# A change to a kernel

A Trainium2 kernel in raw Bass. Each change is traced through the code before it is run; then its result is given, and at the end why.

## The inputs

From the reference program:

~~~python
D_MODEL = 1024
BATCH = 1
SEQ = 512
DEPTH = 2
CHUNK = 64
Q_BLOCK = 128
ROPE_THETA = 10000.0
NORM_EPS = 1e-6
A_HEADS = 4
A_QK_DIM = 64
A_V_DIM = 2 * A_QK_DIM
B_HEADS = 8
B_Q_RANK = 256
B_KV_RANK = 128
B_NOPE_DIM = 64
B_ROPE_DIM = 32
B_V_DIM = 64
C_HEADS = 16
C_HEAD_DIM = 64
C_WIDTH = C_HEADS * C_HEAD_DIM
A_Q_COLS = A_HEADS * 2 * A_QK_DIM
A_V_COLS = A_HEADS * A_V_DIM
AB_IN_SPLITS = (A_Q_COLS, A_Q_COLS, A_V_COLS, B_Q_RANK, B_KV_RANK, B_ROPE_DIM)
AB_IN_DIM = sum(AB_IN_SPLITS)
AB_OUT_DIM = A_HEADS * A_V_DIM + B_HEADS * B_V_DIM
D_FF = ((8 * D_MODEL // 3 + 255) // 256) * 256
N_EVEN = (DEPTH + 1) // 2
N_ODD = DEPTH // 2
kernel_name = "hybrid_diff_mla_stickbreak_trunk"
_drawn_inputs = setup_inputs
def setup_inputs(seed: int = 0) -> dict:
    key = jax.random.key(seed)
    keys = list(jax.random.split(key, 32))
    def dense(shape, fan_in):
        return jax.random.normal(keys.pop(), shape, jnp.float32) * fan_in ** -0.5
    def gain(shape):
        return 1.0 + 0.02 * jax.random.normal(keys.pop(), shape, jnp.float32)
    return {
        "x": jax.random.normal(keys.pop(), (BATCH, SEQ, D_MODEL), jnp.float32),
        "norm_mix": gain((DEPTH, D_MODEL)),
        "norm_ffn": gain((DEPTH, D_MODEL)),
        "ab_w_in": dense((N_EVEN, D_MODEL, AB_IN_DIM), D_MODEL),
        "a_q_norm": gain((N_EVEN, A_QK_DIM)),
        "a_k_norm": gain((N_EVEN, A_QK_DIM)),
        "a_lambda": 0.1 * jax.random.normal(keys.pop(), (N_EVEN, 4, A_QK_DIM), jnp.float32),
        "a_out_norm": gain((N_EVEN, A_V_DIM)),
        "b_q_a_norm": gain((N_EVEN, B_Q_RANK)),
        "b_w_q_b": dense((N_EVEN, B_Q_RANK, B_HEADS * (B_NOPE_DIM + B_ROPE_DIM)), B_Q_RANK),
        "b_kv_a_norm": gain((N_EVEN, B_KV_RANK)),
        "b_w_kv_b": dense((N_EVEN, B_KV_RANK, B_HEADS * (B_NOPE_DIM + B_V_DIM)), B_KV_RANK),
        "b_q_nope_norm": gain((N_EVEN, B_NOPE_DIM)),
        "b_q_rope_norm": gain((N_EVEN, B_ROPE_DIM)),
        "b_k_nope_norm": gain((N_EVEN, B_NOPE_DIM)),
        "b_k_rope_norm": gain((N_EVEN, B_ROPE_DIM)),
        "ab_w_out": dense((N_EVEN, AB_OUT_DIM, D_MODEL), AB_OUT_DIM),
        "c_w_in": dense((N_ODD, D_MODEL, 3 * C_WIDTH), D_MODEL),
        "c_w_out": dense((N_ODD, C_WIDTH, D_MODEL), C_WIDTH),
        "ffn_w_gate": dense((DEPTH, D_MODEL, D_FF), D_MODEL),
        "ffn_w_up": dense((DEPTH, D_MODEL, D_FF), D_MODEL),
        "ffn_w_down": dense((DEPTH, D_FF, D_MODEL), D_FF),
    }
def setup_inputs(seed=0):
    import zlib
    import numpy as np
    out = dict(_drawn_inputs(seed))
    spreads = {}
    factors = {'norm_ffn': 3.15,
     'a_q_norm': 4.466,
     'a_k_norm': 5.018,
     'a_out_norm': 4.832,
     'b_q_a_norm': 8.0,
     'b_kv_a_norm': 8.0,
     'b_q_nope_norm': 8.0,
     'b_q_rope_norm': 8.0,
     'b_k_nope_norm': 8.0,
     'b_k_rope_norm': 8.0}
    for name, (base, spread) in spreads.items():
        noise = np.random.default_rng([zlib.crc32(name.encode()), seed]).standard_normal(out[name].shape)
        drawn = base * np.exp(spread * noise) if base else spread * noise
        out[name] = jnp.asarray(drawn.astype(out[name].dtype))
    for name, factor in factors.items():
        out[name] = (out[name] * factor).astype(out[name].dtype)
    return out
~~~

## The kernel

This version passes the check below. Parts that the changes do not touch are left out, as marked.

~~~python
import math
import numpy as np
import concourse.bass as bass
from concourse import mybir
F32 = mybir.dt.float32
F32R = mybir.dt.float32r
ALU = mybir.AluOpType
ACT = mybir.ActivationFunctionType
AX = mybir.AxisListType.X
P = 128
D = 1024
SEQ = 512
KT = D // P
NB = SEQ // P
# ... lines 15 to 19 left out
B_HEADS, B_NOPE, B_ROPE, B_V = 8, 64, 32, 64
B_QK = B_NOPE + B_ROPE
# ... lines 22 to 42 left out
SW = [max(256, (b + 1) * P) for b in range(NB)]
# ... lines 44 to 46 left out
TWS = sum(TW)
MATS = ["ident", "ones"]
V_GAIN = 0
V_AO, V_BQL, V_BKVL, V_BQ, V_BK, V_LAM = 32, 33, 35, 36, 37, 38
# ... lines 51 to 54 left out
Z_LAT = 144
# ... lines 56 to 66 left out
T_L = 516
T_R = 524
# ... lines 69 to 73 left out
T_BQ = 541
# ... lines 75 to 78 left out
Z_B = (Z_B0, Z_B1)
T_N = 549
def width_of(g):
    if g < G_PJ[0]:
        return 2 * LAT
    if G_B <= g < G_B + 4:
        return 4 * (B_NOPE + B_V) if (g - G_B) % 2 else 8 * B_QK
# ... lines 86 to 89 left out
def trunk(nc, xt, w_ab, w_in, w_down, mats, masks_a, masks_c, tabs, rows, vecs, out):
    cursor = [nc.sbuf_base]
    def place(name, shape, dt, at=None):
# ... lines 93 to 99 left out
    def pair(name, shape, at=None):
# ... lines 101 to 118 left out
    qb, _ = place("qb", [P, B_HEADS, NB, B_QK], F32)
    kb, _ = place("kb", [P, B_HEADS, NB, B_NOPE], F32)
    vb0 = cursor[0]
    (vbhi, vblo), _ = pair("vb", [P, NB, B_HEADS * B_V])
    pt0 = cursor[0]
    (pthi, ptlo), _ = pair("pt", [P, TWS])
    pn, _ = place("pn", [P, TWS], F32)
# ... lines 126 to 136 left out
    assert vb0 == phase0 + 2 * half + 4 * B_HEADS * NB * (B_QK + B_NOPE)
# ... lines 138 to 141 left out
    bk_sq, end = place("bk_sq", [P, 2, 4 * B_NOPE], F32, at=phase0 + half + half // 2)
# ... lines 143 to 147 left out
    assert end <= q0 + 4 * B_HEADS * NB * B_QK
# ... lines 149 to 157 left out
    kb0 = q0 + 4 * B_HEADS * NB * B_QK
# ... lines 159 to 196 left out
    def S(name):
        if name not in sems:
            sems[name] = nc.alloc_semaphore(name)
        return sems[name]
# ... lines 201 to 204 left out
    def v(col, n=1, rows=P):
# ... lines 206 to 212 left out
    def at_norm(n, what, value):
        return S("norm_" + what), value + n * {"sq": KT, "hi": KT, "lo": KT, "sum": KT - 1}.get(what, 1)
# ... lines 215 to 221 left out
    def split_hi(act, g, s, use, width=W_IN):
        act.wait_ge(S(f"w_in{s}"), 16 * use)
        wait(act, "chunk_done", g - (WSLOTS - 1))
        nc.scalar.activation(whi[:, s, 0:width], wraw[:, s, 0:width], ACT.Copy).then_inc(S("w_hi"), 1)
# ... lines 226 to 262 left out
    ROOT = {n: i for i, n in enumerate(("lat", "b0", "b1", "q0", "k0", "k1", "q1", "o0", "o1", "o2", "o3", "n1", "n2",
# ... lines 264 to 271 left out
    def rs_mean_dve(dve, name, scale, b):
        dve.wait_ge(S("rs_sum"), SUM[name] + 1)
        nc.vector.tensor_scalar(tiny[:, T_M:T_M + NB], bank[b][:, 0:NB], scale, EPS, ALU.mult,
                                ALU.add).then_inc(S("rs_mean"), 1)
    def rs_act(act, name, n):
        r = ROOT[name]
# ... lines 278 to 281 left out
        nc.scalar.activation(y, y, ACT.Exp, scale=-0.5).then_inc(S("rs_exp"), 1)
    def rs_newton_dve(dve, name, n, at):
        r = ROOT[name]
# ... lines 285 to 290 left out
        nc.vector.scalar_tensor_tensor(tiny[:, at:at + n], a, 1.5, y, ALU.add, ALU.mult).then_inc(S("rs_root"), 1)
    def rs_spread_pe(pe, name, b):
        pe.wait_ge(S("rs_root"), ROOT[name] + 1)
# ... lines 294 to 298 left out
    def norm_act(act, n, d):
        nc.scalar.activation(hhi[:, d, :], x[:, d, :], ACT.Copy,
                             scale=v(V_GAIN + KT * n + d)).then_inc(S("norm_hi"), 1)
# ... lines 302 to 335 left out
    def need_h(pe, n):
        def first(kt):
            pe.wait_ge(*at_norm(n, "lo", kt + 1))
# ... lines 339 to 373 left out
    def ffn_pe(pe, L, n):
        g_first = (G_FFN0, G_FFN1)[L]
        for s in range(2):
# ... lines 377 to 419 left out
            def need_f(kt):
                pe.wait_ge(*at_net(L, "lo", s * HALF_F + kt + 1))
# ... lines 422 to 430 left out
    def ffn_act(act, L, n_next):
        g_first = (G_FFN0, G_FFN1)[L]
        for s in range(2):
            g0 = g_first + s * FFN_HALF
            def tile(i, j):
# ... lines 436 to 444 left out
                nc.scalar.activation(tile_at(fhi, f), as3(fa[:], f), ACT.Copy).then_inc(S("net_hi"), 1)
# ... lines 446 to 490 left out
    def spread(ap, shape):
        return ap.broadcast_to(shape)
    def col(t, n=1):
        return tiny[:, t:t + n]
    def at_lat(i):
        return (S("lat"), i + 1) if i < NB - 1 else (S("chunk_done"), G_LAT + 4)
    def lat_pe(pe):
        for kt in range(KT):
            g, k = kt // 2, kt % 2
            c = slice(k * LAT, (k + 1) * LAT)
            pe.wait_ge(*at_norm(0, "lo", kt + 1))
# ... lines 502 to 528 left out
    def lat_mean_dve(dve):
# ... lines 530 to 533 left out
        for t, scale in ((T_E, EPS), (T_EQ, EPS / A_SCALE ** 2)):
            nc.vector.tensor_scalar(col(t, NB), col(T_M + 3 * NB, NB), scale, None, ALU.mult).then_inc(S("l_eps"), 1)
# ... lines 536 to 541 left out
    def lat_scale_dve(dve):
        for i in range(NB):
            if i == 0:
                dve.wait_ge(S("rs_root"), ROOT["lat"] + 1)
# ... lines 546 to 549 left out
    def lat_scale_act(act, i):
        act.wait_ge(S("l_kr"), i + 1)
        nc.scalar.activation(latn[:, i, B_QRANK:LAT_AT[2]], bank[i][:, B_QRANK:LAT_AT[2]], ACT.Copy,
                             scale=col(Z_LAT + NB + i)).then_inc(S("l_kv"), 1)
# ... lines 554 to 565 left out
    LAT_V = (V_BQL, V_BQL + 1, V_BKVL)
    def lat_parts(k):
        return (qlhi[:, k, :], qllo[:, k, :]) if k < 2 else (kvhi[:], kvlo[:])
    def lat_hi_act(act, k):
        act.wait_ge(S("l_tr"), k + 1)
        nc.scalar.activation(lat_parts(k)[0], bank[LAT_BANK[k]][:], ACT.Copy,
                             scale=v(LAT_V[k])).then_inc(S("l_hi"), 1)
    def lat_lo_dve(dve, k):
        dve.wait_ge(S("l_hi"), k + 1)
        hi, lo = lat_parts(k)
        nc.vector.scalar_tensor_tensor(lo, bank[LAT_BANK[k]][:], v(LAT_V[k]), hi, ALU.mult,
                                       ALU.subtract).then_inc(S("l_lo"), 1)
    def rope_kr_dve(dve):
# ... lines 579 to 582 left out
        o = krpad[:, :, B_NOPE:B_QK]
        nc.vector.memset(krpad[:, :, 0:B_NOPE], 0.0)
# ... lines 585 to 597 left out
    def kr_hi_act(act):
        act.wait_ge(S("kr_t"), 1)
        r = slice(B_NOPE, B_QK)
        nc.scalar.activation(bkhi[r, :], bank[LAT_BANK[0]][r, :], ACT.Copy).then_inc(S("kr_hi"), 1)
    def kr_lo_dve(dve):
        dve.wait_ge(S("kr_hi"), 1)
        r = slice(B_NOPE, B_QK)
        nc.vector.tensor_tensor(bklo[r, :], bank[LAT_BANK[0]][r, :], bkhi[r, :], ALU.subtract).then_inc(S("kr_lo"), 1)
    KV_BANK = (2, 3, 5)
    BQ_N, BKV_N = 4 * B_QK, 4 * (B_NOPE + B_V)
    def at_bq(hf, i):
        return (S("bq"), 3 * hf + i + 1) if i < NB - 1 else (S("chunk_done"), G_B + 2 * hf + 1)
    def at_bkv(hf, i):
        return (S("bkv"), 3 * hf + i + 1) if i < NB - 1 else (S("chunk_done"), G_B + 2 * hf + 2)
    def bq_pe(pe, hf, i):
        g, n = G_B + 2 * hf, NB * hf + i
# ... lines 614 to 625 left out
    def bkv_pe(pe, hf, i):
        g, n = G_B + 2 * hf + 1, NB * hf + i
# ... lines 628 to 632 left out
        o, c = bank[KV_BANK[n % 3]][:, 0:BKV_N], slice(i * P, (i + 1) * P)
        nc.tensor.matmul(o, kvhi[:, c], whi[:, slot(g), 0:BKV_N], start=True, stop=False)
        nc.tensor.matmul(o, kvlo[:, c], whi[:, slot(g), 0:BKV_N], start=False, stop=False)
        nc.tensor.matmul(o, kvhi[:, c], wlo[:, slot(g), 0:BKV_N], start=False,
                         stop=True).then_inc(S("bkv" if i < NB - 1 else "chunk_done"), 1)
    def bq_act(act, hf, i):
        n = NB * hf + i
        act.wait_ge(*at_bq(hf, i))
        if n == 0:
            act.wait_ge(S("tabs"), 4)
            act.wait_ge(S("cmask"), 1)
        y = bank[i % 2][:, 0:BQ_N].rearrange("p (h n) -> p h n", h=4)
        nc.scalar.activation(qb[:, 4 * hf:4 * hf + 4, i, :], y, ACT.Copy).then_inc(S("bq_ev"), 1)
        if n >= 2:
            act.wait_ge(S("bq_sum"), n - 1)
        nc.scalar.activation(bq_sq[:, i % 2, :], bank[i % 2][:, 0:BQ_N], ACT.Square).then_inc(S("bq_sq"), 1)
    def bq_dve(dve, hf, i):
        dve.wait_ge(S("bq_sq"), NB * hf + i + 1)
        y = bq_sq[:, i % 2, :].rearrange("p (h n) -> p h n", h=4)
        nc.vector.reduce_sum(tiny[:, T_BS + 48 * hf + i:T_BS + 48 * hf + 16:NB], y[:, :, 0:B_NOPE], AX)
        nc.vector.reduce_sum(tiny[:, T_BS + 48 * hf + 32 + i:T_BS + 48 * hf + 48:NB], y[:, :, B_NOPE:B_QK], AX).then_inc(S("bq_sum"), 1)
    def bkv_act(act, hf, i):
        n = NB * hf + i
        act.wait_ge(*at_bkv(hf, i))
        c = slice(256 * hf, 256 * hf + 256)
        nc.scalar.activation(vbhi[:, i, c], bank[KV_BANK[n % 3]][:, 256:512], ACT.Copy)
        if n >= 2:
            act.wait_ge(S("bk_sum"), n - 1)
        nc.scalar.activation(bk_sq[:, i % 2, :], bank[KV_BANK[n % 3]][:, 0:256], ACT.Square).then_inc(S("bk_sq"), 1)
    def bkv_dve(dve, hf, i):
        n = NB * hf + i
        b = bank[KV_BANK[n % 3]]
        dve.wait_ge(S("bk_sq"), n + 1)
        nc.vector.tensor_copy(kb[:, 4 * hf:4 * hf + 4, i, :],
                              b[:, 0:256].rearrange("p (h n) -> p h n", h=4)).then_inc(S("bk_ev"), 1)
        c = slice(256 * hf, 256 * hf + 256)
        nc.vector.tensor_tensor(vblo[:, i, c], b[:, 256:512], vbhi[:, i, c], ALU.subtract).then_inc(S("bv_lo"), 1)
        nc.vector.reduce_sum(tiny[:, T_BS + 48 * hf + 16 + i:T_BS + 48 * hf + 32:NB], bk_sq[:, i % 2, :].rearrange("p (h n) -> p h n", h=4),
                             AX).then_inc(S("bk_sum"), 1)
    def b_mean_dve(dve, hf):
        dve.wait_ge(S("bq_sum"), NB * hf + NB)
        dve.wait_ge(S("bk_sum"), NB * hf + NB)
        nc.vector.scalar_tensor_tensor(col(T_M, 32), col(T_BS + 48 * hf, 32), 1.0 / B_NOPE, spread(col(T_EPS), [P, 32]),
                                       ALU.mult, ALU.add)
        nc.vector.scalar_tensor_tensor(col(T_M + 32, 16), col(T_BS + 48 * hf + 32, 16), 1.0 / B_ROPE,
                                       spread(col(T_EPS), [P, 16]), ALU.mult, ALU.add).then_inc(S("rs_mean"), 1)
    def b_pair_dve(dve, pr):
# ... lines 680 to 686 stand in the diff
        def tab(a, n):
            return spread(tbq[:, :, a:a + n].rearrange("p (o i) n -> p o i n", o=1), [P, 2, NB, n])
        def root(at, n):
            return spread(col(z + at, 8).rearrange("p (h i o) -> p h i o", h=2, o=1), [P, 2, NB, n])
# ... lines 691 to 698 stand in the diff
        nc.vector.tensor_tensor(q[:, :, :, c:B_QK], q[:, :, :, c:B_QK], t, ALU.add).then_inc(S("b_rope"), 1)
# ... lines 700 to 705 stand in the diff
    def pj_of(i):
        return bank[PJ[i // 2]][:, 256 * (i % 2):256 * (i % 2) + 256]
    def pj_pe(pe, p, c, i):
        g = G_PJ[p] + c
        if i == 0:
            pe.wait_ge(S("w_lo"), g + 1)
        if c == 0 and p > 0 and i % 2 == 0:
            if p <= 4:
                pe.wait_ge(S("pj_c"), 2 * (p - 1) + i // 2 + 1)
            else:
                pe.wait_ge(S("va_lo"), NB * (p - 5) + i + 2)
        o = pj_of(i)
        for k in range(4):
            w = slice(256 * k, 256 * k + 256)
            nc.tensor.matmul(o, tok(hhi, 4 * c + k, i), whi[:, slot(g), w], start=(c == 0 and k == 0 and i % 2 == 0),
                             stop=False, skip_group_check=True)
            nc.tensor.matmul(o, tok(hlo, 4 * c + k, i), whi[:, slot(g), w], start=False, stop=False,
                             skip_group_check=True)
            last = nc.tensor.matmul(o, tok(hhi, 4 * c + k, i), wlo[:, slot(g), w], start=False,
                                    stop=(c == 1 and k == 3), skip_group_check=True)
        if i == NB - 1:
            last.then_inc(S("chunk_done"), 1)
        elif c == 1 and i == 1:
            last.then_inc(S("pj"), 1)
    def qk_act(act, p, t):
        n = 2 * p + t
        act.wait_ge(*at_pj(p, t))
        wait(act, "pj_sum", n)
        nc.scalar.activation(pj_sq[:], bank[PJ[t]][:], ACT.Square).then_inc(S("pj_sq"), 1)
    def qk_of(p):
        return ((qa, tq), (ka, tk))[p // 2]
    def qk_dve(dve, p, t):
        dst, tab = qk_of(p)
        s = A_DIM // 2
        y = bank[PJ[t]][:].rearrange("p (i j n) -> p i j n", i=2, n=A_DIM)
        u = t2[:, 512 * t:512 * t + 512].rearrange("p (i j n) -> p i j n", i=2, n=A_DIM)
        o = dst[:, p % 2, 2 * t:2 * t + 2, :].rearrange("p i (j n) -> p i j n", n=A_DIM)
        def of(a, w):
            return spread(tab[:, 2 * t:2 * t + 2, a:a + w].rearrange("p i (j n) -> p i j n", j=1), [P, 2, 4, w])
        if t == 0:
            dve.wait_ge(S("tabs"), 4)
            wait(dve, "pj_add", p)
        dve.wait_ge(S("pj_sq"), 2 * p + t + 1)
        nc.vector.tensor_tensor(u[:, :, :, 0:s], y[:, :, :, s:2 * s], of(A_DIM, s), ALU.mult)
        nc.vector.tensor_tensor(u[:, :, :, s:2 * s], y[:, :, :, 0:s], of(A_DIM + s, s), ALU.mult)
        nc.vector.tensor_tensor(o, y, of(0, A_DIM), ALU.mult).then_inc(S("pj_c"), 1)
# ... lines 752 to 758 left out
    def k_scale_pool(pool, p):
        pool.wait_ge(S("pj_add"), p + 1)
        pool.wait_ge(S("rs_root"), ROOT[GROUPS[p]] + 1)
        o = ka[:, p - 2, :, :].rearrange("p i (j n) -> p (i j) n", n=A_DIM)
        z = col(Z_K + 16 * (p - 2), 16).rearrange("p (n o) -> p n o", o=1)
        nc.gpsimd.tensor_tensor(o, o, spread(z, [P, 16, A_DIM]), ALU.mult).then_inc(S("pj_k"), 1)
    def qk_mean_dve(dve, p):
        dve.wait_ge(S("pj_sum"), 2 * p + 2)
        e, n = ((T_EQ, A_DIM * A_SCALE ** 2), (T_E, A_DIM))[p // 2]
        e = spread(col(e, NB).rearrange("p (i o) -> p i o", o=1), [P, NB, 4])
# ... lines 769 to 771 left out
    def va_act(act, p, t):
        act.wait_ge(*at_pj(p, t))
        for i in (2 * t, 2 * t + 1):
            nc.scalar.activation(vahi[p - 4][:, i, :], pj_of(i), ACT.Copy,
                                 scale=col(Z_LAT + 3 * NB + i)).then_inc(S("va_hi"), 1)
    def va_dve(dve, p, t):
        dve.wait_ge(S("va_hi"), NB * (p - 4) + 2 * t + 2)
        for i in (2 * t, 2 * t + 1):
            nc.vector.scalar_tensor_tensor(valo[p - 4][:, i, :], pj_of(i), col(Z_LAT + 3 * NB + i),
                                           vahi[p - 4][:, i, :], ALU.mult, ALU.subtract).then_inc(S("va_lo"), 1)
    PO = (0, 256, 512, 896)
    PT_AT = ((0, 0, SEQ), (SEQ, P, SEQ), (SEQ + 384 + P, P, SEQ))
    V_AT = (0, SEQ, SEQ + 384 + 256, SEQ + 384)
    def p_of(t, b):
        return t[:, PO[b]:PO[b] + SW[b]]
    def pt_trans_pe(pe):
        for c, blocks in enumerate((((0, 0), (1, 0), (2, 0), (3, 0)), ((1, 1), (2, 1), (3, 1)), ((3, 3), (2, 2), (3, 2)))):
            for n, (b, kb) in enumerate(blocks):
                at = (4 - len(blocks) + n) * P
                last = nc.tensor.transpose(bank[c][:, at:at + P], pn[:, PO[b] + kb * P:PO[b] + (kb + 1) * P], M["ident"])
            last.then_inc(S("h_t"), 1)
    def pt_parts(t, c):
        at, lo, hi = PT_AT[c]
        return t[:, at:at + hi - lo], bank[c][:, lo:hi]
    def b_score_of(b):
        return (bank[0][:, 0:256], bank[0][:, 256:512], bank[1][:, 0:384], bank[2][:])[b]
    def b_scores_pe(pe, u):
        pe.wait_ge(S("h_qlo"), u + 1)
        pe.wait_ge(S("h_klo"), u + 1)
        if u == 0:
            pe.wait_ge(S("kr_lo"), 1)
        else:
            pe.wait_ge(S("h_plo"), 3 * u)
        for b in range(NB):
            o, w = b_score_of(b), SW[b]
            for n, (a, c) in enumerate(((bqhi, bkhi), (bqhi, bklo), (bqlo, bkhi))):
                nc.tensor.matmul(o, a[0:B_QK, b * P:(b + 1) * P], c[0:B_QK, 0:w], start=(n == 0), stop=False,
                                 skip_group_check=True)
            last = nc.tensor.matmul(o[:, w - 256:w], ident_r[:], cmask[:, 0 if b == 0 else 1, :], start=False,
                                    stop=True, skip_group_check=True)
            if b:
                last.then_inc(S("h_s"), 1)
    B_MAX = ((0, 2), (2, 1), (3, 1))
    def b_max_dve(dve, u, c):
        b, n = B_MAX[c]
        dve.wait_ge(S("h_s"), 3 * u + c + 1)
        o = bank[0][:].rearrange("p (b n) -> p b n", b=2) if c == 0 else b_score_of(b)
        nc.vector.tensor_reduce(col(T_NM + b, n), o, AX, ALU.max, negate=True).then_inc(S("h_nm"), 1)
    def b_exp_act(act, u, b):
# ... lines 821 to 834 stand in the diff
    def b_pt_act(act, u, c):
        act.wait_ge(S("h_t"), 3 * u + c + 1)
        hi, src = pt_parts(pthi, c)
        nc.scalar.activation(hi, src, ACT.Copy).then_inc(S("h_phi"), 1)
    def b_pt_dve(dve, u, c):
        dve.wait_ge(S("h_phi"), 3 * u + c + 1)
        hi, src = pt_parts(pthi, c)
        nc.vector.tensor_tensor(pt_parts(ptlo, c)[0], src, hi, ALU.subtract).then_inc(S("h_plo"), 1)
    def b_values_pe(pe, u, kb):
        pe.wait_ge(S("h_plo"), 3 * u + min(kb + 1, 3))
        if kb == 0:
            wait(pe, "h_mlo", u)
        c = slice(P * (u // 2), P * (u // 2) + P)
        for n, (a, t) in enumerate(((vbhi, pthi), (vbhi, ptlo), (vblo, pthi))):
            last = nc.tensor.matmul(bank[OUT][:, TQ[kb]:SEQ], a[:, kb, c], t[:, V_AT[kb]:V_AT[kb] + TW[kb]],
                                    start=(kb == 0 and n == 0), stop=(kb == NB - 1 and n == 2))
        if kb == NB - 1:
            last.then_inc(S("h_o"), 1)
    def b_out_act(act, u):
        act.wait_ge(S("h_o"), u + 1)
        r = slice(64 * (u % 2), 64 * (u % 2) + 64)
        nc.scalar.activation(mhi[r, A_HEADS + u // 2, :], bank[OUT][r, :], ACT.Copy).then_inc(S("h_mhi"), 1)
    def b_out_dve(dve, u):
        dve.wait_ge(S("h_mhi"), u + 1)
        r = slice(64 * (u % 2), 64 * (u % 2) + 64)
        nc.vector.tensor_tensor(mlo[r, A_HEADS + u // 2, :], bank[OUT][r, :], mhi[r, A_HEADS + u // 2, :],
# ... lines 861 to 866 stand in the diff
            pe.wait_ge(S("bv_lo"), 2 * NB)
        for i in range(NB):
            last = nc.tensor.transpose(bank[TRQ][0:B_QK, i * P:(i + 1) * P], qb[:, u, i, :], M["ident"])
        last.then_inc(S("h_qt"), 1)
        if u:
            pe.wait_ge(S("h_klo"), u)
        else:
            pe.wait_ge(S("kr_lo"), 1)
        for i in range(NB):
            last = nc.tensor.transpose(bank[TRK][0:B_NOPE, i * P:(i + 1) * P], kb[:, u, i, :], M["ident"])
        last.then_inc(S("h_kt"), 1)
    def b_qk_act(act, u):
        act.wait_ge(S("h_qt"), u + 1)
        nc.scalar.activation(bqhi[0:B_QK, :], bank[TRQ][0:B_QK, :], ACT.Copy,
                             scale=tiny[0:B_QK, T_BQ:T_BQ + 1]).then_inc(S("h_qhi"), 1)
        act.wait_ge(S("h_kt"), u + 1)
        nc.scalar.activation(bkhi[0:B_NOPE, :], bank[TRK][0:B_NOPE, :], ACT.Copy,
                             scale=v(V_BK, rows=B_NOPE)).then_inc(S("h_khi"), 1)
    def b_qk_dve(dve, u):
        dve.wait_ge(S("h_qhi"), u + 1)
        nc.vector.scalar_tensor_tensor(bqlo[0:B_QK, :], bank[TRQ][0:B_QK, :], tiny[0:B_QK, T_BQ:T_BQ + 1], bqhi[0:B_QK, :],
                                       ALU.mult, ALU.subtract).then_inc(S("h_qlo"), 1)
        dve.wait_ge(S("h_khi"), u + 1)
        nc.vector.scalar_tensor_tensor(bklo[0:B_NOPE, :], bank[TRK][0:B_NOPE, :], v(V_BK, rows=B_NOPE),
                                       bkhi[0:B_NOPE, :], ALU.mult, ALU.subtract).then_inc(S("h_klo"), 1)
    OF_B = dict(s=3, mx=0, nm=3, e=NB, r=3, p=NB, t=3, phi=3, plo=3)
    def at_a(what, value):
        return S("h_" + what), value + B_HEADS * OF_B.get(what, 1)
    def a_score_of(b, j):
        if b < 2:
            return bank[b][:, 256 * j:256 * j + 256]
        return bank[(2, 6)[j]][:, 0:384] if b == 2 else bank[j][:]
    def a_scores_pe(pe, u, b):
        if b == 0:
            pe.wait_ge(*at_a("qlo", 2 * u + 2))
            pe.wait_ge(*at_a("klo", u + 1))
            if u == 0:
                pe.wait_ge(S("h_plo"), 3 * B_HEADS)
            else:
                pe.wait_ge(*at_a("plo", 3 * u))
        if b == 2 and u == 0:
            pe.wait_ge(S("va_lo"), NB + 2)
        w = SW[b]
        for j in range(2):
            if b == 3:
                pe.wait_ge(*at_a("e", 8 * u + 2 * j + 2))
            o = a_score_of(b, j)
# ... lines 914 to 922 left out
    def a_max_dve(dve, u, b):
# ... lines 924 to 933 left out
        if b == 0 and u % 2 == 0:
            dve.wait_ge(S("rs_root"), ROOT[GROUPS[u // 2]] + 1)
        nc.vector.scalar_tensor_tensor(col(T_NM + 2 * b, 2), col(T_MX + 2 * b, 2), -1.0, zq(u, b, 0, 2), ALU.mult,
                                       ALU.mult).then_inc(S("h_nm"), 1)
    def a_exp_act(act, u, b):
        act.wait_ge(*at_a("nm", NB * u + b + 1))
        for j in range(2):
            nc.scalar.activation(p_of((pn, e1)[j], b), a_score_of(b, j), ACT.Exp, bias=col(T_NM + 2 * b + j),
                                 scale=zq(u, b, j), accum_out=col(T_L + 2 * b + j)).then_inc(S("h_e"), 1)
    def a_probs_dve(dve, u, c):
        b, n = B_MAX[c]
        l = col(T_L + 2 * b, 2 * n).rearrange("p (b j) -> p b j", j=2)
        dve.wait_ge(*at_a("e", 8 * u + 2 * (b + n)))
        nc.vector.reciprocal(col(T_R + b, n), l[:, :, 1]).then_inc(S("h_r"), 1)
        dve.wait_ge(*at_a("r", 3 * u + c + 1))
        nc.vector.scalar_tensor_tensor(col(T_RHO + b, n), l[:, :, 0], col(T_NLAM), col(T_R + b, n), ALU.mult,
                                       ALU.mult).then_inc(S("a_rho"), 1)
        dve.wait_ge(S("a_rho"), 3 * u + c + 1)
        for k in range(b, b + n):
            nc.vector.scalar_tensor_tensor(p_of(pn, k), p_of(e1, k), col(T_RHO + k), p_of(pn, k), ALU.mult,
                                           ALU.add).then_inc(S("h_p"), 1)
# ... lines 955 to 960 left out
    def a_pt_act(act, u, c):
        act.wait_ge(*at_a("t", 3 * u + c + 1))
        hi, src = pt_parts(pthi, c)
        nc.scalar.activation(hi, src, ACT.Copy).then_inc(S("h_phi"), 1)
# ... lines 965 to 968 left out
    def a_values_pe(pe, u, kb):
        pe.wait_ge(*at_a("plo", 3 * u + min(kb + 1, 3)))
        if kb == 0:
            if u == 0:
                pe.wait_ge(S("h_mlo"), B_HEADS)
            else:
                pe.wait_ge(S("a_og"), u)
        hi, lo = vahi[u // 2], valo[u // 2]
        c = slice(P * (u % 2), P * (u % 2) + P)
        for n, (a, t) in enumerate(((hi, pthi), (hi, ptlo), (lo, pthi))):
# ... lines 979 to 982 left out
    def a_qk_pe(pe, u):
        pe.wait_ge(S("pj_add"), u // 2 + 1)
        if u == 0:
            pe.wait_ge(S("h_qlo"), B_HEADS)
            pe.wait_ge(S("h_klo"), B_HEADS)
# ... lines 988 to 998 left out
    def a_qk_act(act, u):
        act.wait_ge(*at_a("qt", u + 1))
        for j in range(2):
            r = slice(64 * j, 64 * j + 64)
            nc.scalar.activation(aqhi[r, j, :], bank[TRQ][r, :], ACT.Copy).then_inc(S("h_qhi"), 1)
        act.wait_ge(*at_a("kt", u + 1))
        nc.scalar.activation(akhi[:], bank[TRK][:], ACT.Copy).then_inc(S("h_khi"), 1)
# ... lines 1006 to 1012 left out
    def a_zero_dve(dve):
        dve.wait_ge(S("h_s"), 3 * B_HEADS)
        for t in (aqhi, aqlo):
            nc.vector.memset(t[64:128, 0, :].bitcast(F32), 0.0)
            nc.vector.memset(t[0:64, 1, :].bitcast(F32), 0.0)
    def a_osq_act(act, u):
# ... lines 1019 to 1022 left out
        nc.scalar.activation(on[:], bank[OUT][:], ACT.Copy, scale=col(T_OG)).then_inc(S("a_og"), 1)
# ... lines 1024 to 1041 left out
    def a_mhi_act(act, u):
        act.wait_ge(S("a_on"), u + 1)
        nc.scalar.activation(mhi[:, u, :], on[:], ACT.Copy).then_inc(S("h_mhi"), 1)
# ... lines 1045 to 1052 left out
    def ob_pe(pe, u, e):
        g = G_OB + u
        pe.wait_ge(S("w_lo"), g + 1)
        if u == 0 and e == 0:
            pe.wait_ge(S("h_mlo"), B_HEADS)
# ... lines 1058 to 1124 left out
        for kb in range(NB):
# ... lines 1126 to 1134 left out
    def c_chain_act(act, u, j, b):
# ... lines 1136 to 1140 left out
        nc.scalar.activation(a, a, ACT.Exp, scale=-1.0).then_inc(S(f"c_ex{j}"), 1)
# ... lines 1142 to 1155 left out
        for kb in range(NB):
# ... lines 1157 to 1184 left out
        for kb in range(NB):
# ... lines 1186 to 1201 left out
    def c_slot_act(act, u, t):
        act.wait_ge(S(f"c_{t}y"), u + 1)
        for j in range(2):
            r = slice(C_DIM * j, C_DIM * (j + 1))
            if t == "k":
                nc.scalar.activation(ck[0:C_DIM, j, :], cyk[r, :], ACT.Copy).then_inc(S("c_khi"), 1)
            else:
                for half in range(2):
                    nc.scalar.activation(cqhi[C_DIM * half:C_DIM * (half + 1), j, :], cyq[r, :],
                                         ACT.Copy).then_inc(S("c_qhi"), 1)
# ... lines 1212 to 1232 left out
    def c_v_act(act, u):
        act.wait_ge(S("c_vt"), u + 1)
        src, hi, _ = c_v_parts()
        nc.scalar.activation(hi, src, ACT.Copy).then_inc(S("c_vhi"), 1)
    def c_v_dve(dve, u):
        dve.wait_ge(S("c_vhi"), u + 1)
        src, hi, lo = c_v_parts()
        nc.vector.tensor_tensor(lo, src, hi, ALU.subtract).then_inc(S("c_vlo"), 1)
    with nc.Block() as block:
# ... lines 1242 to 1269 left out
            sp.dma_start(crawm[:], masks_c[:, :]).then_inc(S("crawm_in"), 16)
            row, down = 0, 0
            for s in range(2):
                run(G_FFN0 + s * FFN_HALF, 2 * HALF_F, w_in, row, W_IN)
                row += 2 * HALF_F
                run(G_FFN0 + s * FFN_HALF + 2 * HALF_F, KT, w_down, down, W_DOWN)
                down += KT
            run(G_C, 3 * C_PAIRS, w_in, row, W_IN)
            row += 3 * C_PAIRS
            run(G_OUT1, KT, w_in, row, W_IN)
            row += KT
            for s in range(2):
                run(G_FFN1 + s * FFN_HALF, 2 * HALF_F, w_in, row, W_IN)
                row += 2 * HALF_F
                run(G_FFN1 + s * FFN_HALF + 2 * HALF_F, KT, w_down, down, W_DOWN)
                down += KT
            for d in range(KT):
                sp.wait_ge(*at_net(1, "x", KT + d + 1))
                sp.dma_start(out[d, :, :], x[:, d, :]).then_inc(S("out"), 16)
            sp.wait_ge(S("out"), 16 * KT)
        @block.gpsimd
        def _(pool):
            def run(g0, n, width):
                loops = n // WSLOTS
                if loops > 1:
                    with pool.Fori(0, loops) as i:
                        for j in range(WSLOTS):
                            split_lo(pool, i * WSLOTS + (g0 + j), slot(g0 + j), width)
                else:
                    loops = 0
                for k in range(loops * WSLOTS, n):
                    split_lo(pool, g0 + k, slot(g0 + k), width)
            def lo(g):
                split_lo(pool, g, slot(g), width_of(g))
            def table(dst, at, gain_at, n):
                nc.gpsimd.tensor_tensor(dst[:], rawt[:, at:at + NB * n].rearrange("p (i n) -> p i n", i=NB),
                                        spread(rawg[:, gain_at:gain_at + n].rearrange("p (i n) -> p i n", i=1),
                                               [P, NB, n]), ALU.mult).then_inc(S("tabs"), 1)
            for g in range(5):
                lo(g)
            pool.wait_ge(S("tabs_in"), 16)
            pool.wait_ge(S("rows_in"), 16)
            table(tbk, NB * 2 * A_DIM, 4 * A_DIM + 2 * B_ROPE, 2 * B_ROPE)
            lo(5)
            table(tq, 0, 0, 2 * A_DIM)
            table(tk, 0, 2 * A_DIM, 2 * A_DIM)
            table(tbq, NB * 2 * A_DIM, 4 * A_DIM, 2 * B_ROPE)
# ... lines 1317 to 1326 stand in the diff
                    qk_add_pool(pool, 1 + u // 2)
                elif u in (3, 5):
                    k_scale_pool(pool, (u + 1) // 2)
            for u in range(A_HEADS):
                lo(22 + u)
            lo(26)
            for d in range(KT):
                norm_pool(pool, 1, d)
                if d % 2:
                    lo(G_OA + 3 + d // 2)
            for L, g_first in ((0, G_FFN0), (1, G_FFN1)):
                run(g_first + 3, 2 * HALF_F - 3, W_IN)
                run(g_first + 2 * HALF_F, KT, W_DOWN)
                run(g_first + FFN_HALF, 2 * HALF_F, W_IN)
                gd = g_first + FFN_HALF + 2 * HALF_F
                run(gd, 3, W_DOWN)
                for d in range(KT):
                    if L == 0:
                        norm_pool(pool, 2, d)
                    if gd + d + 3 < N_CHUNKS:
                        split_lo(pool, gd + d + 3, slot(gd + d + 3), width_of(gd + d + 3))
                if L == 0:
                    run(G_C + 3, 3 * C_PAIRS - 3, W_IN)
                    run(G_OUT1, 3, W_IN)
                    for d in range(KT):
                        norm_pool(pool, 3, d)
                        split_lo(pool, G_OUT1 + d + 3, slot(G_OUT1 + d + 3), width_of(G_OUT1 + d + 3))
        @block.scalar
        def _(act):
            act.preload_act_table_set("natural_log_exp_and_others")
            act.dma_start(vec[:], vecs[:, :]).then_inc(S("vec_in"), 16)
            act.wait_ge(S("vec_in"), 16)
            for d in range(KT):
                act.wait_ge(S(f"x_in{d}"), 16)
                norm_act(act, 0, d)
                if d % 2 == 0:
                    hi_static(act, d // 2)
            hi_static(act, 4)
            for i in range(NB):
                lat_sq_act(act, i)
            hi_static(act, 5)
            rs_act(act, "lat", 16)
            act.wait_ge(S("lam_sum"), 1)
            nc.scalar.activation(tiny[:, T_LE:T_LE + 2], bank[5][:, 0:2], ACT.Exp).then_inc(S("lam_exp"), 1)
            for i in range(NB):
                lat_scale_act(act, i)
            hi_static(act, 6)
            for k in range(3):
                lat_hi_act(act, k)
            hi_static(act, 7)
            for t in range(2):
                qk_act(act, 0, t)
            hi_static(act, 8)
            for i in range(NB):
                bq_act(act, 0, i)
            hi_static(act, 9)
            for i in range(NB):
                bkv_act(act, 0, i)
            kr_hi_act(act)
            for i in range(2):
                bq_act(act, 1, i)
            rs_act(act, "b0", 48)
            hi_static(act, 10)
            for i in range(2, NB):
                bq_act(act, 1, i)
            hi_static(act, 11)
            for i in range(NB):
                bkv_act(act, 1, i)
            rs_act(act, "b1", 48)
            hi_static(act, 12)
            b_qk_act(act, 0)
            for t in range(2):
                qk_act(act, 1, t)
            hi_static(act, 13)
            for u in range(B_HEADS):
                if u:
                    b_out_act(act, u - 1)
                b_exp_act(act, u, 0)
# ... lines 1405 to 1410 stand in the diff
                    qk_act(act, 1 + u // 2, 1)
                if u == 6:
                    va_act(act, 4, 1)
                if u < B_HEADS - 1:
                    b_qk_act(act, u + 1)
                else:
                    a_qk_act(act, 0)
                for c in range(3):
                    b_pt_act(act, u, c)
                hi_static(act, 14 + u)
                if u == 6:
                    rs_act(act, "q1", 16)
                if u in (1, 3):
                    qk_act(act, 2 + u // 2, 0)
                if u in (5, 7):
                    va_act(act, 2 + u // 2, 0)
            b_out_act(act, B_HEADS - 1)
            for u in range(A_HEADS):
                if u:
                    a_osq_act(act, u - 1)
                a_exp_act(act, u, 0)
                if u:
                    rs_act(act, f"o{u - 1}", NB)
                a_exp_act(act, u, 1)
                if u == 0:
                    va_act(act, 5, 1)
                a_exp_act(act, u, 2)
                a_exp_act(act, u, 3)
                if u:
                    a_mhi_act(act, u - 1)
                hi_static(act, 22 + u)
                if u < A_HEADS - 1:
                    a_qk_act(act, u + 1)
                for c in range(3):
                    a_pt_act(act, u, c)
            hi_static(act, 26)
            a_osq_act(act, A_HEADS - 1)
            rs_act(act, f"o{A_HEADS - 1}", NB)
            a_mhi_act(act, A_HEADS - 1)
            for d in range(KT):
                oa_act(act, d)
            rs_act(act, "n1", NB)
            ffn_act(act, 0, 2)
            act.preload_act_table_set("natural_log_exp_and_others")
            rs_act(act, "n2", NB)
            def c_act(u, nxt, hi):
                if u is not None:
                    for b in range(3):
                        c_chain_act(act, u, 0, b)
                    if not is_first(u):
                        c_lower_act(u - 1, 1)
                    c_chain_act(act, u, 1, 0)
                    if not is_first(u):
# ... lines 1464 to 1490 left out
            def c_lower_act(u, j):
                act.wait_ge(S("c_o"), u * 2 + (j + 1))
                nc.scalar.activation(co[C_DIM * j:C_DIM * (j + 1), :], bank[CO][C_DIM:P, :],
                                     ACT.Copy).then_inc(S("c_lower"), 1)
            def cout_act(u, j):
                act.wait_ge(S("c_out"), u * 2 + (j + 1))
                r = slice(C_DIM * j, C_DIM * (j + 1))
                nc.scalar.activation(tile_at(mhi, u, r), as3(co[r, :], u), ACT.Copy).then_inc(S("c_mhi"), 1)
# ... lines 1499 to 1507 left out
        def _(dve):
# ... lines 1509 to 1521 left out
            nc.vector.tensor_copy(ident_r[:], M["ident"])
            for i in range(NB):
                lat_sum_dve(dve, i)
            lat_mean_dve(dve)
            rs_newton_dve(dve, "lat", 16, Z_LAT)
            lat_scale_dve(dve)
            dve.wait_ge(S("lam_exp"), 1)
            nc.vector.tensor_tensor(tiny[:, T_LD:T_LD + 1], tiny[:, T_LE + 1:T_LE + 2], tiny[:, T_LE:T_LE + 1],
                                    ALU.subtract).then_inc(S("lam"), 1)
            dve.wait_ge(S("lam"), 1)
            nc.vector.tensor_scalar(tiny[:, T_NLAM:T_NLAM + 1], tiny[:, T_LD:T_LD + 1], -LAM0, None,
                                    ALU.add).then_inc(S("lam"), 1)
            dve.wait_ge(S("lam"), 2)
            dve.wait_ge(S("masks_in"), 16)
            nc.vector.tensor_copy(cmask[:], rawm[:]).then_inc(S("cmask"), 1)
            lat_lo_dve(dve, 0)
            lat_lo_dve(dve, 1)
            rope_kr_dve(dve)
            lat_lo_dve(dve, 2)
            for t in range(2):
                qk_dve(dve, 0, t)
            for i in range(NB):
                bq_dve(dve, 0, i)
            for i in range(NB):
                bkv_dve(dve, 0, i)
            b_mean_dve(dve, 0)
            for i in range(2):
                bq_dve(dve, 1, i)
            kr_lo_dve(dve)
            rs_newton_dve(dve, "b0", 48, Z_B[0])
            for i in range(2, NB):
                bq_dve(dve, 1, i)
            for i in range(NB):
                bkv_dve(dve, 1, i)
            b_mean_dve(dve, 1)
            b_pair_dve(dve, 0)
            nc.vector.memset(pthi[:, SEQ + 384:SEQ + 384 + P].bitcast(F32), 0.0)
            nc.vector.memset(ptlo[:, SEQ + 384:SEQ + 384 + P].bitcast(F32), 0.0)
            rs_newton_dve(dve, "b1", 48, Z_B[1])
            b_qk_dve(dve, 0)
            for t in range(2):
                qk_dve(dve, 1, t)
            for u in range(B_HEADS):
                b_max_dve(dve, u, 0)
                if u:
                    b_out_dve(dve, u - 1)
                b_max_dve(dve, u, 1)
                b_max_dve(dve, u, 2)
                if u in (1, 3, 5):
                    qk_mean_dve(dve, {1: 0, 3: 2, 5: 3}[u])
                if u in (2, 4):
                    qk_dve(dve, 1 + u // 2, 1)
                if u == 6:
                    va_dve(dve, 4, 1)
# ... lines 1576 to 1582 stand in the diff
                    a_qk_dve(dve, 0)
                for c in range(3):
                    b_pt_dve(dve, u, c)
                if u == 1:
                    rs_newton_dve(dve, "q0", 16, Z_Q)
                elif u in (3, 5):
                    rs_newton_dve(dve, ("k0", "k1")[u // 4], 16, Z_K + 16 * (u // 4))
                elif u == 6:
                    qk_mean_dve(dve, 1)
                    rs_newton_dve(dve, "q1", 16, Z_Q + 16)
                if u % 2 == 0 and u < 6:
                    b_pair_dve(dve, u // 2 + 1)
                if u in (1, 3):
                    qk_dve(dve, 2 + u // 2, 0)
                if u in (5, 7):
                    va_dve(dve, 2 + u // 2, 0)
            for u in range(A_HEADS):
                a_max_dve(dve, u, 0)
                if u == 0:
                    b_out_dve(dve, B_HEADS - 1)
                a_max_dve(dve, u, 1)
                if u:
                    a_omean_dve(dve, u - 1)
                if u == 0:
                    va_dve(dve, 5, 1)
                a_max_dve(dve, u, 2)
                if u:
                    rs_newton_dve(dve, f"o{u - 1}", NB, Z_O)
                a_max_dve(dve, u, 3)
                a_probs_dve(dve, u, 0)
                a_probs_dve(dve, u, 1)
                if u:
                    a_on_dve(dve, u - 1)
                a_probs_dve(dve, u, 2)
                if u:
                    a_mlo_dve(dve, u - 1)
                ob_dve(dve, u, 0)
                if u < A_HEADS - 1:
                    a_qk_dve(dve, u + 1)
                for c in range(3):
                    a_pt_dve(dve, u, c)
                ob_dve(dve, u, 1)
            u = A_HEADS - 1
            a_omean_dve(dve, u)
            rs_newton_dve(dve, f"o{u}", NB, Z_O)
            a_on_dve(dve, u)
            a_mlo_dve(dve, u)
# ... lines 1630 to 1691 left out
        def _(pe):
# ... lines 1693 to 1723 left out
            for u in range(B_HEADS):
                p, c = 2 + u // 2, u % 2
                b_scores_pe(pe, u)
                if u < B_HEADS - 1:
# ... lines 1728 to 1827 left out
def layout(i):
# ... lines 1829 to 1842 left out
    wkv = a["b_w_kv_b"][0].reshape(B_KVRANK, B_HEADS, B_NOPE + B_V)
    b = []
    for hf in range(2):
        h = slice(4 * hf, 4 * hf + 4)
        b.append(tokens(wq[:, hf * 4 * B_QK:(hf + 1) * 4 * B_QK], 2))
        b.append(np.concatenate([wkv[:, h, 0:B_NOPE].reshape(1, P, -1), wkv[:, h, B_NOPE:].reshape(1, P, -1)], axis=2))
# ... lines 1849 to 1878 left out
    vecs[:B_NOPE, V_BQ], vecs[B_NOPE:B_QK, V_BQ] = a["b_q_nope_norm"][0], 1.0
    vecs[:B_NOPE, V_BK] = a["b_k_nope_norm"][0]
# ... lines 1881 to 1897 left out
~~~

## The check

Each version is built for the chip and then run in the instruction-level simulator with its race detector on. The run must end, and the outputs must be finite and agree with the reference within bounds. A version can fail by a data race, a semaphore race, a deadlock, NaN or inf, wrong values, a read of memory that it has not written, or a refusal by the build. The simulator fills memory that was never written with NaN and refuses most reads of bytes that still belong to an earlier tile.

## Change 1, to the kernel above

~~~diff
--- before.py
+++ after.py
@@ -680,7 +680,6 @@
         hf, h, z = pr // 2, 2 * pr, Z_B[pr // 2] + 8 * (pr % 2)
         dve.wait_ge(S("rs_root"), ROOT[f"b{hf}"] + 1)
         dve.wait_ge(S("bq_ev"), NB * hf + NB)
-        dve.wait_ge(S("bk_ev"), NB * hf + NB)
         q = qb[:, h:h + 2, :, :]
         s, c = B_ROPE // 2, B_NOPE
         t = t2b[:].rearrange("p (h i n) -> p h i n", h=2, i=NB)
@@ -691,8 +690,6 @@
         nc.vector.tensor_tensor(t[:, :, :, 0:s], q[:, :, :, c + s:B_QK], tab(B_ROPE, s), ALU.mult).then_inc(S("b_rope"), 1)
         nc.vector.tensor_tensor(t[:, :, :, s:B_ROPE], q[:, :, :, c:c + s], tab(B_ROPE + s, s),
                                 ALU.mult).then_inc(S("b_rope"), 1)
-        nc.vector.tensor_tensor(q[:, :, :, 0:c], q[:, :, :, 0:c], root(0, c), ALU.mult)
-        nc.vector.tensor_tensor(kb[:, h:h + 2, :, :], kb[:, h:h + 2, :, :], root(16, B_NOPE), ALU.mult)
         dve.wait_ge(S("b_rope"), 4 * pr + 2)
         nc.vector.tensor_tensor(q[:, :, :, c:B_QK], q[:, :, :, c:B_QK], tab(0, B_ROPE), ALU.mult).then_inc(S("b_rope"), 1)
         dve.wait_ge(S("b_rope"), 4 * pr + 3)
@@ -700,6 +697,15 @@
         dve.wait_ge(S("b_rope"), 4 * pr + 4)
         nc.vector.tensor_tensor(q[:, :, :, c:B_QK], q[:, :, :, c:B_QK], root(32, B_ROPE),
                                 ALU.mult).then_inc(S("b_qk"), 1)
+    def b_pair_pool(pool, pr):
+        hf, h, z = pr // 2, 2 * pr, Z_B[pr // 2] + 8 * (pr % 2)
+        pool.wait_ge(S("rs_root"), ROOT[f"b{hf}"] + 1)
+        pool.wait_ge(S("bq_ev"), NB * hf + NB)
+        pool.wait_ge(S("bk_ev"), NB * hf + NB)
+        for t, at in ((qb, 0), (kb, 16)):
+            o = t[:, h:h + 2, :, 0:B_NOPE].rearrange("p h i n -> p (h i) n")
+            nc.gpsimd.tensor_tensor(o, o, spread(col(z + at, 8).rearrange("p (j o) -> p j o", o=1), [P, 8, B_NOPE]),
+                                    ALU.mult).then_inc(S("b_nope"), 1)
     GROUPS = ("q0", "q1", "k0", "k1", "v0", "v1")
     def at_pj(p, t):
         return (S("pj"), p + 1) if t == 0 else (S("chunk_done"), G_PJ[p] + 2)
@@ -821,14 +827,15 @@
         act.wait_ge(S("h_nm"), 3 * u + max(b, 1))
         nc.scalar.activation(p_of(pn, b), b_score_of(b), ACT.Exp, bias=col(T_NM + b), scale=1.0,
                              accum_out=col(T_L + b)).then_inc(S("h_e"), 1)
-    def b_probs_dve(dve, u, c):
+    def b_inv_dve(dve, u, c):
         b, n = B_MAX[c]
         dve.wait_ge(S("h_e"), NB * u + b + n)
         nc.vector.reciprocal(col(T_R + b, n), col(T_L + b, n)).then_inc(S("h_r"), 1)
-        dve.wait_ge(S("h_r"), 3 * u + c + 1)
+    def b_probs_act(act, u, c):
+        b, n = B_MAX[c]
+        act.wait_ge(S("h_r"), 3 * u + c + 1)
         for j in range(b, b + n):
-            nc.vector.tensor_tensor(p_of(pn, j), p_of(pn, j), spread(col(T_R + j), [P, SW[j]]),
-                                    ALU.mult).then_inc(S("h_p"), 1)
+            nc.scalar.activation(p_of(pn, j), p_of(pn, j), ACT.Copy, scale=col(T_R + j)).then_inc(S("h_p"), 1)
     def b_ptrans_pe(pe, u):
         pe.wait_ge(S("h_p"), NB * u + NB)
         pt_trans_pe(pe)
@@ -861,6 +868,7 @@
                                 ALU.subtract).then_inc(S("h_mlo"), 1)
     def b_qk_pe(pe, u):
         pe.wait_ge(S("b_qk"), u // 2 + 1)
+        pe.wait_ge(S("b_nope"), 2 * (u // 2) + 2)
         if u:
             pe.wait_ge(S("h_qlo"), u)
         else:
@@ -1317,10 +1325,14 @@
             for g in range(6, 10):
                 lo(g)
             qk_add_pool(pool, 0)
-            for g in range(10, 14):
+            lo(10)
+            b_pair_pool(pool, 0)
+            for g in range(11, 14):
                 lo(g)
             for u in range(B_HEADS):
                 lo(14 + u)
+                if u % 2 == 0 and u < 6:
+                    b_pair_pool(pool, u // 2 + 1)
                 if u == 0:
                     qk_add_pool(pool, 1)
                 elif u in (2, 4):
@@ -1405,6 +1417,8 @@
                 b_exp_act(act, u, 1)
                 b_exp_act(act, u, 2)
                 b_exp_act(act, u, 3)
+                for c in range(3):
+                    b_probs_act(act, u, c)
                 if u in (1, 3, 5):
                     rs_act(act, {1: "q0", 3: "k0", 5: "k1"}[u], 16)
                 if u in (2, 4):
@@ -1576,7 +1590,7 @@
                 if u == B_HEADS - 1:
                     a_zero_dve(dve)
                 for c in range(3):
-                    b_probs_dve(dve, u, c)
+                    b_inv_dve(dve, u, c)
                 if u < B_HEADS - 1:
                     b_qk_dve(dve, u + 1)
                 else:
~~~

### Trace

1. The hunks in order.
- `b_pair_dve`: loses the `bk_ev` wait and the nope multiplies on `qb` columns 0:64 and on `kb`.
- New `b_pair_pool`: waits `rs_root`, `bq_ev`, `bk_ev`; multiplies those columns in place on GpSimd; two increments of `b_nope` per pair.
- `b_probs_dve` is split: `b_inv_dve` writes `T_R` and increments `h_r`; `b_probs_act` waits `h_r`, scales `pn` in place on ScalarE and increments `h_p`.
- `b_qk_pe`: adds a wait `b_nope >= 2 * (u // 2) + 2`.
- Pool program: pair 0 after `lo(10)`; pairs 1 to 3 after `lo(14 + u)` for u = 0, 2, 4.
- ScalarE program: three `b_probs_act` calls right after `b_exp_act(act, u, 3)`.
- VectorE program: `b_inv_dve` in the place of `b_probs_dve`.

2. Are the GpSimd operands legal? `qb[:, h:h+2, :, 0:64]` has strides 384 and 96 for h and i, and 4 × 96 = 384, so `(h i)` merges to one dimension of 8. `kb` has 256 and 64, which merge as well. The scalars are 8 columns of `tiny`, broadcast to `[P, 8, 64]`. Everything is in SBUF; `qb`, `kb` and `tiny` are not PSUM, so GpSimd's lack of a PSUM port is not touched.

3. Do Pool and VectorE touch the same bytes? For pair 0 the Pool writes `qb` heads 0:2, columns 0:64, and `kb` heads 0:2. The remaining VectorE instructions use columns c = 64 to 96 of `qb`. These are disjoint. The writers of the source are `bq_act` (`bq_ev`, 4 for hf = 0) and `bkv_dve` (`bk_ev`, 4), and both are waited on. The roots are written by `rs_newton_dve`, covered by `rs_root`. Pair 2 has hf = 1 and waits 8 and 8.

4. Does PE read finished heads? For u = 0, `b_nope >= 2` covers both multiplies of pair 0. For u = 4 the wait is 6, three pairs; for u = 7 it is 8, four pairs. Each increment comes from Pool alone. The `bk_ev` wait dropped from VectorE has moved to the engine that now touches `kb`. This part closes on `pe.wait_ge(S("b_nope"), 2 * (u // 2) + 2)`.

5. Can Pool be late for ever? Pair 1 comes after `lo(14)`, which needs the hi part from `hi_static(act, 14)`, issued by ScalarE at the end of u = 0. Head 2 is the first that needs pair 1. Pair 2 follows `lo(16)`, at the end of u = 2, and is first needed for head 4. The body of the PE loop is partly left out, but no cycle shows in the printed lines here.

6. Is the new data flow through `pn` ordered? `b_inv_dve(u, 0)` waits `h_e >= 4u + 2`, c = 1 waits 4u + 3, c = 2 waits 4u + 4. So `h_r` at 3u + c + 1 implies that the matching exps have completed, and the ScalarE read of `pn` is covered through the semaphore. `h_p` gets 2 + 1 + 1 = 4 per head, as `NB * u + NB` in `b_ptrans_pe` demands.

7. Is `T_R` rewritten while ScalarE still reads it? VectorE's next reciprocal comes after `b_pt_dve(u, c)`, which waits `h_phi`; that follows `h_t`, which follows `h_p >= 4u + 4`. All reads of `T_R` for u are done by then. The `T_L` rewrite by the next exp follows `h_r`. No race shows here.

8. The new ScalarE wait sits in a strict FIFO queue, so what VectorE must pass before it increments `h_r` matters. VectorE's order in head u: `b_max` 0, `b_out`, `b_max` 1 and 2, then `qk_mean_dve` for u in (1, 3, 5), then `qk_dve(dve, 1 + u // 2, 1)` for u in (2, 4), `va_dve(dve, 4, 1)` for u = 6, `a_zero_dve` for u = 7, and only then `b_inv_dve`. ScalarE's order: exps 0 to 3, `b_probs_act` 0 to 2, then `rs_act` for (1, 3, 5), then `qk_act(act, 1 + u // 2, 1)` for (2, 4).

9. Head 0: VectorE has no extra work before `b_inv_dve`. It passes after `h_e` 2, 3, 4; `h_r` goes to 3. ScalarE continues. Head 1: `qk_mean_dve(dve, 0)` waits `pj_sum >= 2`, for group 0, whose squares ScalarE made before the head loop. The lines that increment `pj_sum` are left out. `rs_act("q0")` follows `b_probs_act` on ScalarE, but its result is taken by `rs_newton_dve` after `b_inv_dve`. No cycle is visible; `h_r` goes to 6.

10. Head 2: how many `pj_sq` exist? ScalarE has issued `qk_act` for (0,0), (0,1), (1,0), (1,1), and (2,0) at the end of head 1: five increments. VectorE in head 2 reaches `qk_dve(dve, 2, 1)`, with `dve.wait_ge(S("pj_sq"), 2 * p + t + 1)`, that is 6. The sixth increment is in `qk_act(act, 2, 1)`, which ScalarE issues after `b_probs_act(act, 2, 0)`. That one waits `h_r >= 3 * 2 + 0 + 1 = 7`. `h_r` stands at 6, and its seventh increment is in `b_inv_dve(dve, 2, 0)`, behind the blocked `qk_dve`.

11. Could another instruction supply either count? The only printed increments of `pj_sq` are in `qk_act`. `h_r` comes from `b_inv_dve` and, much later on the same VectorE queue, from `a_probs_dve`. So ScalarE waits for VectorE and VectorE for ScalarE. Before the change ScalarE went from exp 3 straight to `qk_act` without needing `h_r`, so no such cycle existed.

12. The remaining places: head 4 repeats the cycle with `pj_sq >= 8`. Head 6 has it in another form, since `va_dve(dve, 4, 1)` waits `va_hi >= 4` before `b_inv_dve` while `va_act(act, 4, 1)` stands behind `b_probs_act`. Neither is reached.

13. Weighing: the Pool move holds in the printed lines, and the data through `pn` and `T_R` is ordered. The cycle at head 2 is in fixed queue order and independent of timing, so the forecast is a hang with `h_r` at 6 and `pj_sq` at 5.

Verdict before the run: it deadlocks (chance of passing: 2 in 100).

### Result

The version deadlocked.

~~~text
DeadlockException: Deadlock detected!
simulate(): machine quiescent with 57 timeline(s) still parked — deadlock:
  core 0 I-1286: parked on SemWait { wait: SyncWait { sync_type: semaphore, id: 162, ant_name: Some("h_r"), wait_mode: sem_ge_imm, wait_value: Some(7), wait_reg: None }, receive_overhead_ns: 8 }
  core 0 I-184: parked on SemWait { wait: SyncWait { sync_type: semaphore, id: 112, ant_name: Some("w_lo"), wait_mode: sem_ge_imm, wait_value: Some(17), wait_reg: None }, receive_overhead_ns: 0 }
  core 0 I-2921: parked on SemWait { wait: SyncWait { sync_type: semaphore, id: 145, ant_name: Some("pj_sq"), wait_mode: sem_ge_imm, wait_value: Some(6), wait_reg: None }, receive_overhead_ns: 7 }
[cut]
~~~

## Trying a fix

Step 10 found it: `h_r` 7 is `b_probs_act(act, 2, 0)`, `pj_sq` 6 is `qk_dve(dve, 2, 1)`; the `w_lo` 17 waiter likely just trails, and the list is cut. Moving the ScalarE loop behind `qk_act` and `va_act` also mends heads 4 and 6.

~~~diff
--- before.py
+++ after.py
@@ -1418,6 +1418,4 @@
                 b_exp_act(act, u, 2)
                 b_exp_act(act, u, 3)
-                for c in range(3):
-                    b_probs_act(act, u, c)
                 if u in (1, 3, 5):
                     rs_act(act, {1: "q0", 3: "k0", 5: "k1"}[u], 16)
@@ -1426,4 +1424,6 @@
                 if u == 6:
                     va_act(act, 4, 1)
+                for c in range(3):
+                    b_probs_act(act, u, c)
                 if u < B_HEADS - 1:
                     b_qk_act(act, u + 1)
~~~

ScalarE now issues its `pj_sq` and `va_hi` increments before it waits for `h_r`, so VectorE reaches `b_inv_dve` in heads 2, 4 and 6. Counts and data are unchanged, and `b_qk_act` and `b_pt_act` still follow the scaling. The remaining risk is a fault that the hang hid: the Pool pairs sharing bytes with a left-out placement, or a left-out wait that leaned on the old order. Nothing printed shows one, so a pass is likely. Chance of passing: 87 in 100.

The patched version passed the check.

The pass confirms that with `b_probs_act` behind `qk_act` and `va_act` all heads get through; the patched version was not run on a chip. The patch cures the cycle and keeps the whole change. It gives up starting the scaling straight after the exps: in heads 1, 3 and 5 it also stands behind `rs_act`, which the cycle did not require. Placing `b_inv_dve` ahead of `qk_dve` and `va_dve` is another place to mend.

## Why change 1 failed

The rule is that ScalarE and VectorE each issue their instructions in program order. The Trainium skill's TensorE page states strict FIFO for the ScalarE and VectorE queues. Before the change the reciprocal and the scaling both stood on VectorE, behind `qk_dve` and `va_dve`, so nothing on ScalarE between exp 3 and `qk_act(act, 1 + u // 2, 1)` or `va_act(act, 4, 1)` waited for that head's scaling; the change put the wait for `h_r` there. A chip would hang too, since both waits are in the program.

The trace in hindsight. The forecast of a hang was right, and step 10 decided it. The message confirms the two awaited values; it does not print the counts reached, which follow from the printed lines. Step 8 had set out the two queue orders that make the cycle. Steps 5 and 9 rest on left-out lines: the body of `split_lo`, most of the PE loop and the increments of `pj_sum`. The failing run settles that heads 0 and 1 get through. It does not itself test the later places in step 12, heads 4 and 6; recounted, both follow from the printed lines. The patched version has neither, since its one move reorders those calls in every head, and its pass also bears out that the Pool move and the new flow through `pn` and `T_R` hold under the check.

To carry over. When part of a step moves to another in-order engine, add its new wait to that queue and list what stands behind it. Then check, for every head and its extra calls, that the engine which must answer does not first wait, itself or through another engine, for something in that list.
